# A change to a kernel

A Trainium2 kernel in raw Bass. Each change is traced through the code before it is run; then its result is given, and at the end why.

## The inputs

From the reference program:

~~~python
D_MODEL = 2048
BATCH = 1
SEQ = 512
DEPTH = 1
CHUNK = 64
N_BRANCH = 4
BRANCH_W = D_MODEL // 4
GMLP_BLOCK = 128
GMLP_GROUPS = 4
GMLP_GW = BRANCH_W // GMLP_GROUPS
HEAD_DIM = 64
N_Q_HEADS = BRANCH_W // HEAD_DIM
N_KV_HEADS = 2
Q_PER_KV = N_Q_HEADS // N_KV_HEADS
WINDOW = 128
WIN_CHUNKS = WINDOW // CHUNK
POOL_WINDOWS = (2, 4, 8, 16)
POOL_GROUPS = 4
POOL_GW = BRANCH_W // POOL_GROUPS
POOL_OUT_GW = D_MODEL // POOL_GROUPS
CONV_W = 31
D_FF = -(-8 * D_MODEL // (3 * 256)) * 256
IN_A = 2 * BRANCH_W
IN_B_Q = N_Q_HEADS * HEAD_DIM
IN_B_KV = N_KV_HEADS * HEAD_DIM
IN_B = IN_B_Q + 2 * IN_B_KV
IN_C = BRANCH_W
IN_D = 2 * BRANCH_W
D_IN = IN_A + IN_B + IN_C + IN_D
NEG = float(np.finfo(np.float32).min)
kernel_name = "hybrid_gated_parallel_mixers_chunk_causal"
_drawn_inputs = setup_inputs
def setup_inputs(seed: int = 0) -> dict:
    key = jax.random.key(seed)
    ks = jax.random.split(key, 32)
    L, D = DEPTH, D_MODEL
    def nrm(k, shape, scale):
        return jax.random.normal(k, shape, jnp.float32) * scale
    def gain(k, shape):
        return 1.0 + nrm(k, shape, 0.05)
    return {
        "x": nrm(ks[0], (BATCH, SEQ, D), 1.0),
        "norm_mix_pre": gain(ks[1], (L, D)),
        "norm_mix_post": gain(ks[2], (L, D)),
        "norm_ffn_pre": gain(ks[3], (L, D)),
        "norm_ffn_post": gain(ks[4], (L, D)),
        "w_in": nrm(ks[5], (L, D, D_IN), D ** -0.5),
        "a_vnorm_g": gain(ks[6], (L, BRANCH_W)),
        "a_vnorm_b": nrm(ks[7], (L, BRANCH_W), 0.02),
        "a_w_s": nrm(ks[8], (L, GMLP_GROUPS, GMLP_BLOCK, GMLP_BLOCK), GMLP_BLOCK ** -0.5),
        "a_b_s": gain(ks[9], (L, GMLP_GROUPS, GMLP_BLOCK)),
        "a_w_out": nrm(ks[10], (L, BRANCH_W, D), BRANCH_W ** -0.5),
        "b_sinks": nrm(ks[11], (L, N_Q_HEADS), 0.5),
        "b_w_out": nrm(ks[12], (L, BRANCH_W, D), BRANCH_W ** -0.5),
        "c_w_map": nrm(ks[13], (L, POOL_GROUPS, POOL_GW, POOL_OUT_GW), POOL_GW ** -0.5),
        "c_scale": gain(ks[14], (L, D)),
        "d_w_dw": nrm(ks[15], (L, CONV_W, BRANCH_W), CONV_W ** -0.5),
        "d_b_dw": nrm(ks[16], (L, BRANCH_W), 0.02),
        "d_ln_g": gain(ks[17], (L, BRANCH_W)),
        "d_ln_b": nrm(ks[18], (L, BRANCH_W), 0.02),
        "d_w_out": nrm(ks[19], (L, BRANCH_W, D), BRANCH_W ** -0.5),
        "w_gate": nrm(ks[20], (L, N_BRANCH, D, D), D ** -0.5),
        "b_gate": nrm(ks[21], (L, N_BRANCH, D), 0.02),
        "w_o": nrm(ks[22], (L, D, D), D ** -0.5),
        "w_ffn_in": nrm(ks[23], (L, D, 2 * D_FF), D ** -0.5),
        "w_ffn_out": nrm(ks[24], (L, D_FF, D), D_FF ** -0.5),
    }
def setup_inputs(seed=0):
    import zlib
    import numpy as np
    out = dict(_drawn_inputs(seed))
    spreads = {}
    factors = {'a_vnorm_g': 3.343,
     'a_vnorm_b': 8.0,
     'a_b_s': 3.03,
     'b_sinks': 8.0,
     'd_b_dw': 3.766,
     'd_ln_g': 2.732,
     'd_ln_b': 8.0,
     'b_gate': 8.0}
    for name, (base, spread) in spreads.items():
        noise = np.random.default_rng([zlib.crc32(name.encode()), seed]).standard_normal(out[name].shape)
        drawn = base * np.exp(spread * noise) if base else spread * noise
        out[name] = __import__('jax').numpy.asarray(drawn.astype(out[name].dtype))
    for name, factor in factors.items():
        out[name] = (out[name] * factor).astype(out[name].dtype)
    return out
~~~

## The kernel

This version passes the check below. Parts that the changes do not touch are left out, as marked.

~~~python
from contextlib import ExitStack
import numpy as np
import concourse.bass as bass
from concourse import mybir
F32 = mybir.dt.float32
F16 = mybir.dt.float16
I32 = mybir.dt.int32
ALU = mybir.AluOpType
ACT = mybir.ActivationFunctionType
AX = mybir.AxisListType
P = 128
D = 2048
S = 512
HS = S // 2
KT = D // P
KP = KT // 2
# ... lines 17 to 19 left out
DFF = 5632
FT = DFF // P
# ... lines 22 to 36 left out
WSCALE = 256.0
UNSCALE = 1.0 / WSCALE
UW = KP * P
STAGES, RING = 8, 4
SU = 7
N_IN = 13
PAIRS = KT // 2
C_D, C_B, C_AV, C_AU, C_C = 0, 4, 7, 9, 11
BRANCHES = (3, 1, 0, 2)
PLAIN_O, PLAIN_FFN = 2, 4
PIECES = (8, 7, 7)
PIECE_AT = (0, 8, 15)
NX = len(PIECES) * PAIRS
# ... lines 50 to 55 left out
U_F = O_UNIT[PAIRS - 1] + SU
U_FS = U_F + 4 * (PLAIN_FFN - 1)
U_X = U_FS + SU * (FT - PLAIN_FFN)
U_END = U_X + SU * NX
Q_X = 4 * N_IN + 20 * PAIRS + 4 * PAIRS + 4 * FT
CS_G, CS_O = 0, 4 * (PAIRS - 1)
CS_F = CS_O + PAIRS - PLAIN_O
CS_X = CS_F + FT - PLAIN_FFN
E_G, E_O = N_IN, N_IN + 4
E_F = E_O + PAIRS
UNIT_AT, UNIT_W, UNIT_SUMS, FREED = [], [], [], []
def plain_units(widths):
    for w in widths:
        FREED.append(len(UNIT_AT) + 1)
        UNIT_AT.append(len(FREED) - 1)
        UNIT_W.append(w)
        UNIT_SUMS.append(0)
def strassen_units(cs, width=UW, order=range(7)):
    u, q = len(UNIT_AT), len(FREED)
    UNIT_AT.extend([(q, q + 2, q + 2, q, q + 1, q + 3, q + 3)[i] for i in order])
# ... lines 76 to 81 stand in the diff
    plain_units((UW,) * 4 + ((2 * P,) if b == 2 else (UW,)))
for jj in range(1, PAIRS):
    for j, b in enumerate(BRANCHES):
        strassen_units(CS_G + 4 * (jj - 1) + j)
        plain_units((2 * P,) if b == 2 else (UW,))
for _ in range(PLAIN_O):
    plain_units((UW,) * 4)
for c in range(PLAIN_O, PAIRS):
    if c >= PAIRS - 4:
        plain_units((UW,))
    assert len(UNIT_AT) == O_UNIT[c]
    strassen_units(CS_O + c - PLAIN_O)
assert len(UNIT_AT) == U_F
# ... lines 95 to 105 stand in the diff
for q in range(len(FREED)):
    slot = q % STAGES if q < Q_X else X_SLOTS[(q - Q_X) % 5]
    had = [r for r in range(max(0, q - 2 * STAGES), q) if SLOT[r] == slot]
    SLOT.append(slot)
    PREV.append(had[-1] if had else None)
    LANDS.append(16 + (LANDS[had[-1]] if had else 0))
DONE = [None] * U_END
FIRST_FFN = [(E_UNIT + [U_F + i for i in range(4)])[n] for n in (0, 4, 1, 5, 2, 3, 6, 7)]
for n, u in enumerate([u for u in range(U_F) if u not in E_UNIT] + FIRST_FFN + list(range(U_F + 4, U_END))):
    DONE[u] = n + 1
RING_UNITS = [u for u in range(U_END) if u not in E_UNIT]
# ... lines 117 to 132 left out
    def up(self):
        self.n += 1
        return self.n
    def now(self):
        return self.n
def at(base, per_turn=0, turn=None):
    return base if turn is None else turn * per_turn + base
def block_program(nc, x, w_in, w_gate, w_branch, w_c, w_o, w_ffn_in, w_ffn_out, vecs_d, rows_d, ws_d,
                  out, x2_spill, t_spill, y_spill):
    with ExitStack() as ctx:
        def sb(name, shape, dt):
            return ctx.enter_context(nc.sbuf_tensor(name, shape, dt))
        def sem(name):
            return ctx.enter_context(nc.semaphore(name))
        K2 = KT * S
        b2 = BT * S
        stage = sb("stage", [P, STAGES, UW], F32)
        wq = sb("wq", [P, RING, 2, UW], F16)
        region_t = sb("region_t", [P, K2], F32)
        region_f = sb("region_f", [P, K2 + K2 + K2 // 2 + K2], F32)
        work = sb("work", [P, 2304], F32)
        vecs = sb("vecs", [P, NV], F32)
        ident = sb("ident", [P, P], F32)
# ... lines 156 to 162 stand in the diff
        lnstat = sb("lnstat", [P, NB, 6], F32)
        lnmv = sb("lnmv", [P, NB, 2], F32)
        lnrs = sb("lnrs", [P, NB], F32)
        smax = sb("smax", [P, 2, 8], F32)
        poolfix = sb("poolfix", [P, 4, 16], F32)
        posi = sb("posi", [P, 16], I32)
        warm = sb("warm", [P, 1], F32)
# ... lines 170 to 174 left out
        H, O, E, X = 0, K2, 2 * K2, 2 * K2 + K2 // 2
# ... lines 176 to 179 left out
        t_ffn = view(region_f, H + 12 * S, 4 * S, F32, "p (u q s) -> p u q s", u=2, q=4)
# ... lines 181 to 206 left out
        h2 = merged
# ... lines 208 to 217 left out
        tset = view(region_t, 0, K2, F16, "p (q i l s) -> p q i l s", q=4, i=KP, l=2)
# ... lines 219 to 222 left out
        cb = view(work, 3 * HS, 2 * S, F32, "p (t s) -> p t s", t=2)
# ... lines 224 to 240 left out
        Q1, Q2, Q3, Q4 = 4, 5, 2, 3
        Y_BANK = 6
        x_landed = [sem(f"x_landed{i}") for i in range(PAIRS)]
        vecs_landed, rows_landed, ws_landed = sem("vecs_landed"), sem("rows_landed"), sem("ws_landed")
        landed = [sem(f"landed{i}") for i in range(STAGES)]
        res_landed = [sem(f"res_landed{i}") for i in range(2)]
        x2_spilled, x2_landed = sem("x2_spilled"), [sem(f"x2_landed{i}") for i in range(4)]
        out_stored = sem("out_stored")
        t_spilled, y_spilled, y_landed = sem("t_spilled"), sem("y_spilled"), [sem(f"y_landed{i}") for i in range(2)]
        t_back = [[sem(f"t_back{p}_{q}") for q in range(4)] for p in range(3)]
        consts_ready, ident_zero, ident_ready, posi_ready = (
# ... lines 252 to 257 stand in the diff
        x_squared, sq_ready, sq_used = sem("x_squared"), sem("sq_ready"), sem("sq_used")
        sum_ready, rms_ready, rinv_ready = sem("sum_ready"), sem("rms_ready"), sem("rinv_ready")
        irms_ready, rinv_copied = sem("irms_ready"), sem("rinv_copied")
        h_hi, h_lo, rinv_scaled = sem("h_hi"), sem("h_lo"), sem("rinv_scaled")
        gate_open, qk_hi, gelu_ready, gate_scaled = sem("gate_open"), sem("qk_hi"), sem("gelu_ready"), sem("gate_scaled")
        mix_scaled = sem("mix_scaled")
        glu_ready = sem("glu_ready")
        conv_added, csq_added = sem("conv_added"), sem("csq_added")
        conv_done, mean_done, centered, csq_ready, var_done, cstd_ready, cnorm_ready, silu_ready, d_hi, d_lo = (
            sem(n) for n in ("conv_done", "mean_done", "centered", "csq_ready", "var_done",
                             "cstd_ready", "cnorm_ready", "silu_ready", "d_hi", "d_lo"))
        vt_done, vt_ready, s_done, s_used, s_shift, exp_ready, prob_ready, pt_done, pt_ready = (
            sem(n) for n in ("vt_done", "vt_ready", "s_done", "s_used", "s_shift", "exp_ready",
                             "prob_ready", "pt_done", "pt_ready"))
        pv_done, b_hi, b_lo = sem("pv_done"), sem("b_hi"), sem("b_lo")
        qk_lo, vt_lo, pt_lo = sem("qk_lo"), sem("vt_lo"), sem("pt_lo")
        av_done, av_used, lnvar_ready, lnstd_ready, vn_ready, sv_done, au_ready, a_hi, a_lo = (
            sem(n) for n in ("av_done", "av_used", "lnvar_ready", "lnstd_ready", "vn_ready",
                             "sv_done", "au_ready", "a_hi", "a_lo"))
        win_ready, win_used, c_hi, c_lo = (
            sem(n) for n in ("win_ready", "win_used", "c_hi", "c_lo"))
        y_used, merged_ready, m_hi, m_lo = (
            sem(n) for n in ("y_used", "merged_ready", "m_hi", "m_lo"))
        osq_ready, osq_used, osum_ready = sem("osq_ready"), sem("osq_used"), sem("osum_ready")
        tail_sq, y_dve = sem("tail_sq"), sem("y_dve")
        x2_ready, x2sq_used, f_gate, f_silu, f_ready, f_hi, f_lo, y_scaled, y_pool, y_sum, y_act = (
            sem(n) for n in ("x2_ready", "x2sq_used", "f_gate", "f_silu", "f_ready", "f_hi", "f_lo",
                             "y_scaled", "y_pool", "y_sum", "y_act"))
        fs_made, fs_hi, fs_lo, fscale_ready, mean2_ready = (
            sem(n) for n in ("fs_made", "fs_hi", "fs_lo", "fscale_ready", "mean2_ready"))
        p1_kept, y_made, y_kept = sem("p1_kept"), sem("y_made"), sem("y_kept")
        act_step, dve_step, pool_step = sem("act_step"), sem("dve_step"), sem("pool_step")
# ... lines 290 to 298 left out
        def _(sp):
            def load(q, src, width=UW):
                if PREV[q] is not None:
                    sp.wait_ge(lo_ready, FREED[PREV[q]])
                sp.dma_start(stage[:, SLOT[q], 0:width], src).then_inc(landed[SLOT[q]], 16)
# ... lines 304 to 347 left out
            def load_x(n, j):
                w = PIECES[n % 3] * P
# ... lines 350 to 357 left out
            last = U_X - SU
            for j in range(4):
                load_x(0, j)
            sp.wait_ge(t_spilled, 16 * PIECE_AT[2])
            sp.wait_ge(unit_done, U_FS)
            bring_sums(1, 3)
            load_x(1, 0)
            sp.wait_ge(unit_done, DONE[last + 1])
            bring_sums(0, 3)
            sp.wait_ge(unit_done, DONE[last + 2])
            bring_sums(0, 1)
            spill_sums(FP - 2)
            sp.wait_ge(unit_done, DONE[last + 3])
            bring_sums(0, 2)
            sp.wait_ge(unit_done, DONE[last + 4])
            bring_sums(0, 0)
            bring_sums(1, 1)
            sp.wait_ge(unit_done, DONE[last + 5])
            bring_sums(1, 2)
            load_x(1, 1)
            sp.wait_ge(unit_done, DONE[last + 6])
# ... lines 379 to 391 left out
            def bring_x2(r, u):
                sp.wait_ge(x2_spilled, 128)
                sp.wait_ge(unit_done, DONE[u])
                some = slice(8 * (r % 2), 8 * (r % 2) + 8)
                sp.dma_start(x2b[:, r // 2, some, :], x2_spill[:, r // 2, some, :]).then_inc(x2_landed[r], 16)
            for n in range(3, NX):
                u = U_X + SU * (n - 1)
                for j in range(4):
                    load_x(n, j)
                    if n % 3 == 1 and j == 2:
                        c = n // 3 - 1
                        sp.wait_ge(y_kept, 2 * c + 2)
                        sp.dma_start(y_spill[:, 2 * c:2 * c + 2, :], cb).then_inc(y_spilled, 16)
# ... lines 405 to 410 left out
            sp.wait_ge(unit_done, DONE[U_END - 2 * SU - 1])
            sp.wait_ge(y_spilled, 16 * (PAIRS - 1))
            sp.dma_start(ffn[:, 0:12, :], y_spill[:, 0:12, :]).then_inc(y_landed[0], 16)
            sp.wait_ge(unit_done, DONE[U_END - SU - 1])
# ... lines 415 to 435 left out
        def _(pool):
# ... lines 437 to 455 left out
            for i in range(BT):
                pool.wait_ge(gate_open, i + 1)
                nc.gpsimd.tensor_tensor(glu[:, i, :], squares[:, 2 * (i % 2), :], squares[:, 2 * (i % 2) + 1, :],
                                        ALU.mult).then_inc(glu_ready, 1)
            pool.wait_ge(evicted1, C_C + 2)
            for g in range(BT):
# ... lines 462 to 464 left out
                for k in range(g + 1):
# ... lines 466 to 468 left out
                    step.up()
                    last = nc.gpsimd.tensor_tensor(dst[:, d:S], src[:, d:S], src[:, 0:S - d], ALU.add)
                    last.then_inc(pool_step, 1)
                    pool.wait_ge(pool_step, step.up())
# ... lines 473 to 478 stand in the diff
                    nc.gpsimd.memset(std[:, :], 0.0).then_inc(pool_step, 1)
                    pool.wait_ge(pool_step, step.up())
                    for b in range(PAIRS):
                        pool.wait_ge(sq_ready, b + 1)
                        nc.gpsimd.tensor_tensor(std[:, :], std[:, :], squares[:, 2 * (b % 2), :], ALU.add).then_inc(pool_step, 1)
# ... lines 484 to 489 stand in the diff
                    pool.wait_ge(sum_ready, 2)
                nc.gpsimd.memset(std[:, :], 0.0).then_inc(pool_step, 1)
                pool.wait_ge(pool_step, step.up())
                for p in range(PAIRS):
                    for t in range(2):
# ... lines 495 to 498 left out
                        nc.gpsimd.tensor_tensor(std[:, :], std[:, :], src, ALU.add).then_inc(osq_used, 1)
# ... lines 500 to 502 left out
            for i, first, n, half in POOL_ADDS:
                pool.wait_ge(y_scaled, i + 1)
                some = x2_part(first, n, half)
                nc.gpsimd.tensor_tensor(some, some, part(ffn, first, n, half), ALU.add).then_inc(y_pool, 1)
        @block.scalar
# ... lines 508 to 515 stand in the diff
                    dst = wq_e[:, E_UNIT.index(u), 0, 0:UNIT_W[u]]
                elif 4 <= u < 8:
                    dst = wq_t[:, u - 4, 0, 0:UNIT_W[u]]
                else:
                    dst = wq[:, WSLOT[u], 0, 0:UNIT_W[u]]
                    if u >= RING:
                        act.wait_ge(unit_done, DONE[WPREV[u]])
                nc.scalar.activation(dst, stage[:, SLOT[q], 0:UNIT_W[u]], ACT.Copy, scale=WSCALE).then_inc(hi_ready, 1)
            def hi_chunk(n):
                for q in range(4 * n, 4 * n + 4):
                    act.wait_ge(landed[q % STAGES], 16 * (q // STAGES + 1))
                act.wait_ge(unit_done, DONE[4 * (n - 2) + 3])
                dst = (wq_t if n % 2 else wq)[:, :, 0, :]
                nc.scalar.activation(dst, stage[:, 4 * (n % 2):4 * (n % 2) + 4, :], ACT.Copy, scale=WSCALE).then_inc(hi_ready, 4)
            def mean_root(src, n, eps, done, value, ready):
                act.wait_ge(done, value)
                nc.scalar.activation(std[:, :], src, ACT.Sqrt, scale=1.0 / n, bias=eps).then_inc(ready, 1)
            def norm_root(i, src, done, value, eps=RMS_EPS):
                act.wait_ge(done, value)
# ... lines 535 to 686 left out
            def keep_product(u, cs, i):
                act.wait_ge(unit_done, DONE[u])
                if cs >= 1:
                    act.wait_ge(c_read, 3 * (cs - 1) + (3, 3, 2)[i])
                nc.scalar.activation(copies[:, i, :], psum[:, Q1, 0:HS], ACT.Copy).then_inc(copied, 1)
# ... lines 692 to 802 left out
            def t_high_ffn(i):
                act.wait_ge(t_made, 2 * KP + i + 1)
                nc.scalar.activation(tset[:, :, i, 0, :], t_ffn[:, i % 2, :, :], ACT.Copy).then_inc(t_hi, 1)
            def silu(j):
                act.wait_ge(f_gate, j + 1)
                nc.scalar.activation(cb[:, 0, :], cb[:, 0, :], ACT.Silu, scale=UNSCALE).then_inc(f_silu, 1)
# ... lines 809 to 848 left out
                hi(u + 8 + i)
            def ffn_chunk(c):
                u, cs = U_FS + SU * (c - PLAIN_FFN), CS_F + c - PLAIN_FFN
                keep_product(u, cs, 1)
# ... lines 853 to 860 stand in the diff
                    f_high(c // 2 - 1)
                hi(u + 7)
                keep_product(u + 4, cs, 2)
                hi(u + 8)
                hi(u + 9)
                hi(u + 10)
            for c in range(PLAIN_FFN, FT):
                ffn_chunk(c)
            def keep_p1(c):
                act.wait_ge(unit_done, DONE[U_X + SU * (3 * c + 2) + 4])
# ... lines 871 to 873 left out
            def y_tile(c, t):
# ... lines 875 to 877 left out
                nc.scalar.activation(o_square, cb[:, t, :], ACT.Square, scale=UNSCALE).then_inc(osq_ready, 1)
# ... lines 879 to 941 left out
        def _(dve):
            step, adds = Count(), Count()
            V = nc.vector
            def lo(u):
# ... lines 946 to 953 left out
                V.scalar_tensor_tensor(out=slot[:, 1, 0:w], in0=stage[:, SLOT[q], 0:w], scalar=WSCALE,
                                       in1=slot[:, 0, 0:w], op0=ALU.mult, op1=ALU.subtract).then_inc(lo_ready, 1)
            def lo_chunk(n):
                slots = wq_t if n % 2 else wq
                dve.wait_ge(hi_ready, 4 * n + 4)
                V.scalar_tensor_tensor(out=slots[:, :, 1, :], in0=stage[:, 4 * (n % 2):4 * (n % 2) + 4, :], scalar=WSCALE,
                                       in1=slots[:, :, 0, :], op0=ALU.mult, op1=ALU.subtract).then_inc(lo_ready, 4)
            def quarters(u):
                return [stage[:, SLOT[UNIT_AT[u] + i], 0:UNIT_W[u]] for i in range(4)]
            def make_s3(u, cs):
                a, c, d, b = quarters(u)
                for q in (UNIT_AT[u], UNIT_AT[u] + 1):
                    dve.wait_ge(landed[SLOT[q]], LANDS[q])
                V.tensor_tensor(c, a, c, ALU.subtract).then_inc(sums_made, 1)
            def make_s2(u, cs):
                a, c, d, b = quarters(u)
                dve.wait_ge(lo_ready, u + 2)
                dve.wait_ge(sums_made, 4 * cs + 1)
                V.tensor_tensor(d, d, c, ALU.subtract).then_inc(sums_made, 1)
            def make_s1(u, cs):
                a, c, d, b = quarters(u)
                dve.wait_ge(sums_made, 4 * cs + 2)
                V.tensor_tensor(a, a, d, ALU.add).then_inc(sums_made, 1)
            def make_s4(u, cs):
                a, c, d, b = quarters(u)
                dve.wait_ge(lo_ready, u + 6)
                V.tensor_tensor(b, b, d, ALU.subtract).then_inc(sums_made, 1)
            def c22_c21(u, cs):
                dve.wait_ge(unit_done, DONE[u + 3])
                dve.wait_ge(copied, 3 * cs + 3)
                V.tensor_tensor(cb[:, 1, 0:HS], psum[:, Q3, 0:HS], copies[:, 2, :], ALU.add).then_inc(c_read, 1)
                V.tensor_tensor(cb[:, 1, HS:S], psum[:, Q2, 0:HS], copies[:, 2, :], ALU.add).then_inc(c_read, 1)
            def c12_c11(u, cs):
# ... lines 987 to 992 stand in the diff
                V.tensor_tensor(t[:, 0, :], t[:, 1, :], t[:, 0, :], ALU.subtract).then_inc(dve_step, 1)
                dve.wait_ge(dve_step, step.up())
                V.tensor_tensor(t[:, 1, :], t[:, 1, :], t[:, 2, :], ALU.subtract).then_inc(dve_step, 1)
                dve.wait_ge(dve_step, step.up())
                V.tensor_tensor(t[:, 3, :], t[:, 3, :], t[:, 1, :], ALU.subtract).then_inc(t_made, 1)
            def t_low(i, t, done):
                dve.wait_ge(t_hi, done)
                V.tensor_tensor(tset[:, :, i, 1, :], t, tset[:, :, i, 0, :], ALU.subtract).then_inc(t_lo, 1)
# ... lines 1001 to 1007 left out
            for v0, v1 in ((V_POST, V_FPRE), (V_FPOST, V_BG)):
                V.tensor_scalar(vecs[:, v0:v1], vecs[:, v0:v1], UNSCALE, None, ALU.mult).then_inc(cs_ready, 1)
# ... lines 1010 to 1022 left out
            def x_low(b):
                for k in (2 * b, 2 * b + 1):
                    dve.wait_ge(h_hi, k + 1)
                    hk = tile_set(h, k)
                    V.scalar_tensor_tensor(out=hk[:, :, 1, :], in0=x_in[:, k, :].rearrange("p (h s) -> p h s", h=2),
                                           scalar=vecs[:, V_PRE + k:V_PRE + k + 1], in1=hk[:, :, 0, :],
                                           op0=ALU.mult, op1=ALU.subtract).then_inc(h_lo, 1)
            def add_squares(b):
# ... lines 1031 to 1033 left out
                V.tensor_tensor(x_squares[:, 0, :, :], x_squares[:, 0, :, :], x_squares[:, SQ_SLOT[b], :, :],
                                ALU.add).then_inc(sq_used, 1)
# ... lines 1036 to 1353 left out
            def gate(jj, j):
                u, cs = U_G + GU * (jj - 1) + (SU + 1) * j, CS_G + 4 * (jj - 1) + j
                following = (u + SU + 1, cs + 1) if cs + 1 < CS_O else None
# ... lines 1357 to 1411 left out
            def o_chunk(c):
                u, cs = O_UNIT[c], CS_O + c - PLAIN_O
                v = O_UNIT[c + 1] if c + 1 < PAIRS else U_F
                following = (v, cs + 1) if c + 1 < PAIRS else None
# ... lines 1416 to 1444 left out
            def add_x(k, n):
                dve.wait_ge(mix_scaled, k + n)
                V.tensor_tensor(res[:, k:k + n, :], res[:, k:k + n, :], mix[:, k:k + n, :], ALU.add).then_inc(x2_ready, n)
# ... lines 1448 to 1450 left out
            def h2_low(k):
# ... lines 1452 to 1454 left out
                V.scalar_tensor_tensor(out=hk[:, :, 1, :], in0=res[:, k, :].rearrange("p (h s) -> p h s", h=2),
                                       scalar=vecs[:, V_FPRE + k:V_FPRE + k + 1], in1=hk[:, :, 0, :],
                                       op0=ALU.mult, op1=ALU.subtract).then_inc(h_lo, 1)
# ... lines 1458 to 1476 left out
            def evict_ffn(c):
# ... lines 1478 to 1481 left out
                dve.wait_ge(unit_done, DONE[last - 2 if c >= 2 else last])
                V.tensor_tensor(cb[:, 0, :], psum[:, bank, :], rinv_sb[:, :], ALU.mult).then_inc(f_gate, 1)
            def f_product(c):
                if c < PLAIN_FFN:
                    dve.wait_ge(unit_done, DONE[U_F + 4 * c - 1 if c else E_UNIT[3]])
                    up = psum[:, FFN_BANK[c] + 1, :]
                else:
                    dve.wait_ge(c_read, 3 * (CS_F + c - PLAIN_FFN) + 2)
                    up = cb[:, 1, :]
                dve.wait_ge(f_silu, c + 1)
                if c >= 4:
# ... lines 1493 to 1499 stand in the diff
                dve.wait_ge(f_ready, 2 * i + 2)
                dve.wait_ge(f_hi, i + 1)
                V.tensor_tensor(f[:, i, :, 1, :], t[:, 2:5, :], f[:, i, :, 0, :], ALU.subtract).then_inc(f_lo, 1)
            def f_sum(i):
                f_sum_321(i)
                f_sum_4(i)
            def f_sum_321(i):
                t = f_pair[i % 2]
                dve.wait_ge(f_lo, i + 1)
                V.tensor_tensor(t[:, 2, :], t[:, 1, :], t[:, 2, :], ALU.subtract).then_inc(dve_step, 1)
                dve.wait_ge(dve_step, step.up())
                V.tensor_tensor(t[:, 0:2, :], t[:, 3, :].unsqueeze(1).to_broadcast([P, 2, HS]), t[:, 1:3, :],
                                ALU.subtract).then_inc(fs_made, 1)
            def f_sum_4(i):
                t = f_pair[i % 2]
                dve.wait_ge(fs_made, 2 * i + 1)
                V.tensor_tensor(t[:, 3, :], t[:, 4, :], t[:, 1, :], ALU.subtract).then_inc(fs_made, 1)
            def f_sums_low(i):
                dve.wait_ge(fs_hi, i + 1)
# ... lines 1519 to 1525 stand in the diff
            lo(u)
            lo(u + 1)
            x_sums(0)
# ... lines 1529 to 1534 left out
            inverse_root(3, beside_root)
            V.tensor_copy(rinv_sb[:, :], rinv).then_inc(rinv_copied, 1)
            V.tensor_reduce(fscale[:, 0:1], psum[:, 7, NB:2 * NB], AX.X, ALU.add).then_inc(dve_step, 1)
            dve.wait_ge(dve_step, step.up())
# ... lines 1539 to 1550 stand in the diff
            x_sums(3)
            lo(u + 3)
            x_low(3)
            evict_ffn(1)
# ... lines 1555 to 1565 left out
            f_sums_low(0)
            x_low(6)
            evict_ffn(2)
            x_sums(7)
# ... lines 1570 to 1594 stand in the diff
                if c % 2:
                    f_sums_low(c // 2 - 1)
# ... lines 1597 to 1604 stand in the diff
                c12_c11(u, cs)
                dve.wait_ge(c_read, 3 * cs + 3)
                V.tensor_tensor(cb[:, 0, :], cb[:, 0, :], rinv_sb[:, :], ALU.mult).then_inc(f_gate, 1)
                lo(u + 10)
            for c in range(PLAIN_FFN, FT):
                ffn_chunk(c)
            def y_sums(c, part):
                b = 4 * (c % 2)
                if part == 0:
                    dve.wait_ge(unit_done, DONE[U_X + SU * (3 * c + 2) + 4])
                    dve.wait_ge(p1_kept, c + 1)
                    V.tensor_tensor(copies[:, 0, :], psum[:, b, HS:S], copies[:, 1, :], ALU.add).then_inc(dve_step, 1)
                    dve.wait_ge(dve_step, step.up())
                    V.tensor_tensor(copies[:, 2, :], psum[:, b + 2, 0:HS], copies[:, 0, :], ALU.add).then_inc(dve_step, 1)
                    V.tensor_tensor(copies[:, 0, :], psum[:, b + 1, 0:HS], copies[:, 0, :], ALU.add).then_inc(dve_step, 1)
# ... lines 1620 to 1623 left out
                    V.tensor_tensor(cb[:, 1, :].rearrange("p (h s) -> p h s", h=2),
                                    psum[:, b + 1, :].rearrange("p (h s) -> p h s", h=2),
                                    copies[:, 2, :].unsqueeze(1).to_broadcast([P, 2, HS]), ALU.add).then_inc(y_made, 1)
                else:
                    dve.wait_ge(unit_done, DONE[U_X + SU * (3 * c + 2) + 6])
                    V.tensor_tensor(cb[:, 0, :].rearrange("p (h s) -> p h s", h=2),
# ... lines 1630 to 1636 stand in the diff
                make_s4(u, cs)
                if n == 0:
                    f_product(FT - 1)
                if following:
                    make_s3(*following)
# ... lines 1642 to 1645 left out
                if following:
# ... lines 1647 to 1651 left out
                if following:
                    lo(u + 8)
                    make_s2(*following)
                    make_s1(*following)
                    lo(u + 9)
                if n % 3 == 2:
                    y_sums(n // 3, 1)
# ... lines 1659 to 1665 stand in the diff
                lo(u + 6)
                dve.wait_ge(unit_done, DONE[u + 2])
                dve.wait_ge(p1_kept, c + 1)
                V.tensor_tensor(copies[:, 0, :], psum[:, b, HS:S], copies[:, 1, :], ALU.add).then_inc(dve_step, 1)
                dve.wait_ge(unit_done, DONE[u + 3])
                dve.wait_ge(dve_step, step.up())
                V.tensor_tensor(copies[:, 2, :], psum[:, b + 2, 0:HS], copies[:, 0, :], ALU.add).then_inc(dve_step, 1)
                dve.wait_ge(dve_step, step.up())
                dve.wait_ge(y_spilled, 16 * c)
                V.tensor_tensor(cb[:, 1, HS:S], psum[:, b + 1, HS:S], copies[:, 2, :], ALU.add).then_inc(y_made, 1)
                dve.wait_ge(unit_done, DONE[u + 4])
                V.tensor_tensor(cb[:, 0, HS:S], psum[:, b + 3, HS:S], copies[:, 1, :], ALU.add).then_inc(y_made, 1)
                dve.wait_ge(unit_done, DONE[u + 5])
                V.tensor_tensor(cb[:, 1, 0:HS], psum[:, b + 1, 0:HS], copies[:, 2, :], ALU.add).then_inc(y_made, 1)
                V.tensor_tensor(copies[:, 0, :], psum[:, b + 1, 0:HS], copies[:, 0, :], ALU.add).then_inc(dve_step, 1)
                last_root(1)
                dve.wait_ge(dve_step, step.up())
                dve.wait_ge(unit_done, DONE[u + 6])
                V.tensor_tensor(cb[:, 0, 0:HS], psum[:, b + 3, 0:HS], copies[:, 0, :], ALU.add).then_inc(y_made, 1)
# ... lines 1685 to 1688 left out
            def scale_y(i):
# ... lines 1690 to 1699 left out
                V.tensor_tensor(part(ffn, first, 4, half), part(ffn, first, 4, half),
                                r.unsqueeze(1).to_broadcast([P, 4, HS]), ALU.mult).then_inc(y_scaled, 1)
            def add_x2(i):
# ... lines 1703 to 1705 left out
                V.tensor_tensor(x2_part(first, n, half), x2_part(first, n, half), part(ffn, first, n, half),
                                ALU.add).then_inc(y_dve, 1)
# ... lines 1708 to 1718 left out
        def _(pe):
# ... lines 1720 to 1918 left out
            def product(u, bank, x, start):
                for i in range(KP):
                    last = three_half(bank, wq[:, WSLOT[u]], i * P, x(i), start and i == 0, i == KP - 1)
                last.then_inc(unit_done, 1)
            def strassen(s, u, cs, first=False, units=0, chunks=0, turn=None):
                pe.wait_ge(lo_ready, at(u + 1, units, turn))
                if not first:
                    pe.wait_ge(copied, at(3 * cs, 3 * chunks, turn))
                product(u, Q1, lambda i: s[:, 1, 0, i], True)
                pe.wait_ge(lo_ready, at(u + 2, units, turn))
                if not first:
                    pe.wait_ge(c_read, at(3 * cs - 1, 3 * chunks, turn))
                product(u + 1, Q2, lambda i: tset[:, 3, i], True)
                pe.wait_ge(lo_ready, at(u + 3, units, turn))
                pe.wait_ge(copied, at(3 * cs + 1, 3 * chunks, turn))
                product(u + 2, Q1, lambda i: tset[:, 1, i], False)
                pe.wait_ge(lo_ready, at(u + 4, units, turn))
                if not first:
                    pe.wait_ge(c_read, at(3 * cs, 3 * chunks, turn))
                product(u + 3, Q3, lambda i: tset[:, 2, i], True)
                pe.wait_ge(lo_ready, at(u + 5, units, turn))
                pe.wait_ge(copied, at(3 * cs + 2, 3 * chunks, turn))
                product(u + 4, Q1, lambda i: tset[:, 0, i], False)
                pe.wait_ge(lo_ready, at(u + 6, units, turn))
                product(u + 5, Q4, lambda i: s[:, 1, 1, i], True)
# ... lines 1944 to 1949 stand in the diff
            pe.wait_ge(h_hi, 1)
            keep_clock(4)
            first_chunk()
            second_chunk()
# ... lines 1954 to 1961 left out
            for j in range(4):
# ... lines 1963 to 1969 left out
                pe.wait_ge(lo_ready, u + 5)
# ... lines 1971 to 1980 left out
            def pair_stage(jj, first=False):
                for j in range(4):
                    u, cs = U_G + GU * (jj - 1) + (SU + 1) * j, CS_G + 4 * (jj - 1) + j
                    strassen(h, u, cs, first and j == 0)
                    pe.wait_ge(lo_ready, u + SU + 1)
# ... lines 1986 to 2008 left out
            for c in (2, 3):
                u = U_F + 4 * (c - 1)
                if c == 3:
                    pe.wait_ge(f_ready, 1)
                plain_tile(u, 0, h2, wq, bank=FFN_BANK[c])
                plain_tile(u + 2, 1, h2, wq, bank=FFN_BANK[c])
            pe.wait_ge(t_lo, 3 * KP)
# ... lines 2016 to 2022 stand in the diff
                for i in range(n):
                    xi = x(i)
                    mm(to, w[:, 0, i * P:i * P + P], xi[:, 0, :], start=first and i == 0, stop=False, skip_group_check=True)
                    mm(to, w[:, 0, i * P:i * P + P], xi[:, 1, :], start=False, stop=False, skip_group_check=True)
                    done = mm(to, w[:, 1, i * P:i * P + P], xi[:, 0, :], start=False, stop=last and i == n - 1,
                              skip_group_check=True)
                done.then_inc(unit_done, 1)
            def x_piece(n):
                c, p = n // 3, n % 3
                u, b, pairs, k = U_X + SU * n, 4 * (c % 2), PIECES[p], PIECE_AT[p]
                def inputs(j, of):
                    pe.wait_ge(lo_ready, u + j + 1)
# ... lines 2035 to 2038 left out
                if n == 0:
                    pe.wait_ge(f_ready, PLAIN_FFN)
# ... lines 2041 to 2050 left out
                if n == 0:
                    pe.wait_ge(c_read, 3 * CS_X)
# ... lines 2053 to 2058 left out
            def last_piece():
                c, u, b, pairs, k = PAIRS - 1, U_END - SU, 4 * ((PAIRS - 1) % 2), PIECES[2], PIECE_AT[2]
                pe.wait_ge(lo_ready, u + 1)
                half_product(u, b, 0, pairs, lambda i: f[:, k + i, 0], False, True)
                pe.wait_ge(lo_ready, u + 2)
                half_product(u + 1, b + 1, 1, pairs, lambda i: sums_tile(2, 3, i), False, True)
                pe.wait_ge(lo_ready, u + 3)
                half_product(u + 2, b, 1, pairs, lambda i: sums_tile(2, 1, i), False, True)
                pe.wait_ge(lo_ready, u + 4)
                half_product(u + 3, b + 2, 0, pairs, lambda i: sums_tile(2, 0, i), False, True)
                pe.wait_ge(lo_ready, u + 5)
# ... lines 2070 to 2076 left out
                pe.wait_ge(lo_ready, u + 6)
# ... lines 2078 to 2080 left out
                pe.wait_ge(lo_ready, u + 7)
# ... lines 2082 to 2113 left out
def _halves(w):
    w = w.reshape(KP, 2, P, -1, 2, P)
    return np.ascontiguousarray(w.transpose(3, 4, 1, 2, 0, 5)).reshape(-1, 4, P, UW)
def _by_k(w):
# ... lines 2118 to 2123 stand in the diff
    a = {k: np.asarray(v) for k, v in inputs.items()}
    cols = np.arange
    o_b, o_c, o_d = 2 * BW, 2 * BW + 768, 2 * BW + 768 + BW
    order = [np.r_[o_d + i * P:o_d + i * P + P, o_d + BW + i * P:o_d + BW + i * P + P] for i in range(BT)]
# ... lines 2128 to 2131 left out
    w_in = np.concatenate([_by_k(proj[:, order[:2 * P]]), _halves(proj[:, order[2 * P:]])]).reshape(-1, P, UW)
    w_gate = np.stack([_halves(a["w_gate"][0, b]) for b in BRANCHES], axis=1)
    w_gate[1:] = w_gate[1:, :, STRASSEN_ORDER]
    w_branch = np.stack([a[n][0][r].reshape(BT, P, PAIRS, 2 * P).transpose(2, 1, 0, 3).reshape(PAIRS, P, UW)
                         for n, r in (("d_w_out", cols(BW)), ("b_w_out", heads), ("a_w_out", cols(BW)))], axis=1)
    w_c = a["c_w_map"][0].reshape(BT, P, 2, 2 * P).transpose(0, 2, 1, 3).reshape(PAIRS, P, 2 * P)
    w_o = _halves(a["w_o"][0])
    w_o[PLAIN_O:] = w_o[PLAIN_O:, STRASSEN_ORDER]
    w_o = w_o.reshape(-1, P, UW)
# ... lines 2141 to 2147 stand in the diff
    w_ffn_out = np.concatenate([down[:, :, STRASSEN_ORDER, k:k + n].reshape(PAIRS, P, -1)
                                for k, n in zip(PIECE_AT, PIECES)], axis=2)
    def by_tile(v):
        return v.reshape(-1, P).T
# ... lines 2152 to 2155 left out
    x = a["x"][0].T.reshape(KT, P, S).transpose(1, 0, 2)
    ws = a["a_w_s"][0].transpose(2, 0, 1)
    arrays = {"x_t": x, "w_in_chunks": w_in, "w_gate_chunks": w_gate, "w_branch_chunks": w_branch, "w_c_chunks": w_c,
              "w_o_chunks": w_o, "w_ffn_in_chunks": w_ffn_in, "w_ffn_out_chunks": w_ffn_out,
# ... lines 2160 to 2171 left out
~~~

## The check

Each version is built for the chip and then run in the instruction-level simulator with its race detector on. The run must end, and the outputs must be finite and agree with the reference within bounds. A version can fail by a data race, a semaphore race, a deadlock, NaN or inf, wrong values, a read of memory that it has not written, or a refusal by the build. The simulator fills memory that was never written with NaN and refuses most reads of bytes that still belong to an earlier tile.

## Change 1, to the kernel above

~~~diff
--- before.py
+++ after.py
@@ -76,6 +76,12 @@
     UNIT_SUMS.extend([(0, 0, 4 * cs + 2, 4 * cs + 3, 4 * cs + 1, 0, 4 * cs + 4)[i] for i in order])
     UNIT_W.extend((width,) * SU)
     FREED.extend((u + 4, u + 5, u + 7, u + 7))
+def added_units(width=UW):
+    u, q = len(UNIT_AT), len(FREED)
+    UNIT_AT.extend((q + 1, q + 3, q, q + 3, q + 1, q + 2, q + 3))
+    UNIT_SUMS.extend((0,) * SU)
+    UNIT_W.extend((width,) * SU)
+    FREED.extend((u + 3, u + 5, u + 6, u + 7))
 for _ in range(N_IN):
     plain_units((UW,) * 4)
 for b in BRANCHES:
@@ -95,11 +101,11 @@
 for _ in range(PLAIN_FFN - 1):
     plain_units((UW,) * 4)
 for c in range(FT - PLAIN_FFN):
-    strassen_units(CS_F + c)
+    added_units()
 assert len(UNIT_AT) == U_X and len(FREED) == Q_X
 for n in range(NX - 1):
-    strassen_units(CS_X + n, PIECES[n % 3] * P)
-strassen_units(CS_X + NX - 1, PIECES[-1] * P, (0, 1, 2, 4, 5, 3, 6))
+    strassen_units(CS_F + n, PIECES[n % 3] * P)
+strassen_units(CS_F + NX - 1, PIECES[-1] * P, (0, 1, 2, 4, 5, 3, 6))
 assert len(UNIT_AT) == U_END
 X_SLOTS = (4, 5, 6, 7, 0)
 SLOT, PREV, LANDS = [], [], []
@@ -156,7 +162,7 @@
         ones = sb("ones", [P, P], F32)
         rms = sb("rms", [P, 4, NB], F32)
         irms = sb("irms", [P, 4, NB], F32)
-        fscale = sb("fscale", [P, 2], F32)
+        fscale = sb("fscale", [P, 3], F32)
         mean2 = sb("mean2", [P, NB], F32)
         rinv_sb = sb("rinv_sb", [P, S], F32)
         std = sb("std", [P, S], F32)
@@ -252,6 +258,7 @@
             sem("consts_ready"), sem("ident_zero"), sem("ident_ready"), sem("posi_ready"))
         cs_ready, wst_masked = sem("cs_ready"), sem("wst_masked")
         hi_ready, lo_ready, sums_made, unit_done = sem("hi_ready"), sem("lo_ready"), sem("sums_made"), sem("unit_done")
+        cd_added, quarters_added = sem("cd_added"), sem("quarters_added")
         copied, c_read, sig_ready, sig_used = sem("copied"), sem("c_read"), sem("sig_ready"), sem("sig_used")
         t_made, t_hi, t_lo, v_made = sem("t_made"), sem("t_hi"), sem("t_lo"), sem("v_made")
         evicted0, evicted1 = sem("evicted0"), sem("evicted1")
@@ -473,6 +480,26 @@
                     src = dst
                 pool.wait_ge(posi_ready, 2)
                 nc.gpsimd.tensor_tensor(src[:, 0:16], src[:, 0:16], poolfix[:, g, :], ALU.mult).then_inc(win_ready, 1)
+            def add_quarter(c, u, i, done):
+                q = UNIT_AT[u]
+                nc.gpsimd.dma_start(stage[:, SLOT[q], :], w_ffn_in[4 * c + i], accum_op=ALU.add).then_inc(done, 16)
+            def sum_cd(c):
+                u = U_FS + SU * (c - PLAIN_FFN) + 1
+                q = UNIT_AT[u]
+                pool.wait_ge(landed[SLOT[q]], LANDS[q])
+                add_quarter(c, u, 0, cd_added)
+            def add_quarters():
+                sum_cd(PLAIN_FFN)
+                for c in range(PLAIN_FFN, FT):
+                    u = U_FS + SU * (c - PLAIN_FFN)
+                    pool.wait_ge(lo_ready, u + 1)
+                    add_quarter(c, u + 4, 3, quarters_added)
+                    pool.wait_ge(lo_ready, u + 2)
+                    add_quarter(c, u + 3, 1, quarters_added)
+                    pool.wait_ge(lo_ready, u + 4)
+                    add_quarter(c, u + 6, 2, quarters_added)
+                    if c + 1 < FT:
+                        sum_cd(c + 1)
             for phase in range(2):
                 if phase == 1:
                     pool.wait_ge(osum_ready, 1)
@@ -484,6 +511,7 @@
                         pool.wait_ge(pool_step, step.up())
                         nc.gpsimd.tensor_tensor(std[:, :], std[:, :], squares[:, 2 * (b % 2) + 1, :], ALU.add).then_inc(x2sq_used, 1)
                         pool.wait_ge(x2sq_used, b + 1)
+                    add_quarters()
                 if phase == 0:
                     pool.wait_ge(m_lo, KT)
                 else:
@@ -508,8 +536,13 @@
         def _(act):
             def hi(u):
                 q = UNIT_AT[u]
+                c, i = (u - U_FS) // SU, (u - U_FS) % SU
                 if UNIT_SUMS[u]:
                     act.wait_ge(sums_made, UNIT_SUMS[u])
+                elif U_FS <= u < U_X and i == 1:
+                    act.wait_ge(cd_added, 16 * (c + 1))
+                elif U_FS <= u < U_X and i in (3, 4, 6):
+                    act.wait_ge(quarters_added, 48 * c + (48 if i == 6 else 32))
                 else:
                     act.wait_ge(landed[SLOT[q]], LANDS[q])
                 if u in E_UNIT:
@@ -853,8 +886,8 @@
                 hi(u + 4)
                 silu(c - 1)
                 hi(u + 5)
-                keep_product(u + 2, cs, 0)
                 hi(u + 6)
+                keep_product(u + 3, cs, 0)
                 if c % 2:
                     f_sums_high(c // 2 - 1)
                 else:
@@ -987,6 +1020,16 @@
                 dve.wait_ge(unit_done, DONE[u + 6])
                 V.tensor_tensor(cb[:, 0, :].rearrange("p (h s) -> p h s", h=2), psum[:, Q3:Q4 + 1, 0:HS],
                                 copies[:, 0:2, :], ALU.add).then_inc(c_read, 1)
+            def sum_halves_signed(t):
+                V.tensor_tensor(t[:, 2, :], t[:, 2, :], t[:, 0, :], ALU.subtract).then_inc(dve_step, 1)
+                dve.wait_ge(dve_step, step.up())
+                V.tensor_tensor(t[:, 0, :], t[:, 1, :], t[:, 0, :], ALU.subtract).then_inc(dve_step, 1)
+                dve.wait_ge(dve_step, step.up())
+                V.scalar_tensor_tensor(out=t[:, 1, :], in0=t[:, 2, :], scalar=-1.0, in1=t[:, 1, :],
+                                       op0=ALU.mult, op1=ALU.subtract).then_inc(dve_step, 1)
+                dve.wait_ge(dve_step, step.up())
+                V.scalar_tensor_tensor(out=t[:, 3, :], in0=t[:, 1, :], scalar=-1.0, in1=t[:, 3, :],
+                                       op0=ALU.mult, op1=ALU.subtract).then_inc(t_made, 1)
             def sum_halves(t):
                 V.tensor_tensor(t[:, 2, :], t[:, 0, :], t[:, 2, :], ALU.subtract).then_inc(dve_step, 1)
                 dve.wait_ge(dve_step, step.up())
@@ -1493,7 +1536,7 @@
                     dve.wait_ge(fs_lo, c // 2 - 1)
                 at_ = 3 if c % 2 else 1
                 V.scalar_tensor_tensor(out=f_pair[c // 2 % 2][:, at_:at_ + 2, :], in0=up.rearrange("p (h s) -> p h s", h=2),
-                                       scalar=fscale[:, 1:2], in1=cb[:, 0, :].rearrange("p (h s) -> p h s", h=2),
+                                       scalar=fscale[:, 1:2] if c < PLAIN_FFN else fscale[:, 2:3], in1=cb[:, 0, :].rearrange("p (h s) -> p h s", h=2),
                                        op0=ALU.mult, op1=ALU.mult).then_inc(f_ready, 1)
             def f_low(i):
                 t = f_pair[i % 2]
@@ -1519,7 +1562,7 @@
                 V.tensor_tensor(f_sums[:, :, 1, :], f_pair[i % 2][:, 0:4, :], f_sums[:, :, 0, :], ALU.subtract).then_inc(fs_lo, 1)
             def x_sums(i):
                 dve.wait_ge(v_made, 2 * i + 2)
-                sum_halves(t_ffn[:, i % 2])
+                sum_halves_signed(t_ffn[:, i % 2])
             def x_low(i):
                 t_low(i, t_ffn[:, i % 2], 2 * KP + i + 1)
             u = U_F + 4
@@ -1539,12 +1582,13 @@
             V.reciprocal(fscale[:, 0:1], fscale[:, 0:1]).then_inc(dve_step, 1)
             dve.wait_ge(dve_step, step.up())
             V.tensor_scalar(fscale[:, 1:2], fscale[:, 0:1], S * UNSCALE, None, ALU.mult).then_inc(fscale_ready, 1)
+            V.tensor_scalar(fscale[:, 2:3], fscale[:, 0:1], -S * UNSCALE, None, ALU.mult).then_inc(fscale_ready, 1)
             V.tensor_scalar(mean2[:, :], rms[:, 2, :], fscale[:, 0:1], None, ALU.mult).then_inc(dve_step, 1)
             dve.wait_ge(dve_step, step.up())
             V.scalar_tensor_tensor(out=mean2[:, :], in0=mean2[:, :], scalar=D * RMS_EPS * S * S, in1=mean2[:, :],
                                    op0=ALU.mult, op1=ALU.mult).then_inc(mean2_ready, 1)
             dve.wait_ge(rinv_copied, 1)
-            dve.wait_ge(fscale_ready, 1)
+            dve.wait_ge(fscale_ready, 2)
             evict_ffn(0)
             x_low(2)
             f_product(0)
@@ -1570,25 +1614,21 @@
             lo(u + 7)
             f_product(2)
             x_low(7)
-            make_s3(U_FS, CS_F)
             lo(u + 8)
             lo(u + 9)
-            make_s2(U_FS, CS_F)
-            make_s1(U_FS, CS_F)
             lo(u + 10)
             lo(u + 11)
             evict_ffn(3)
             def ffn_chunk(c):
                 u, cs = U_FS + SU * (c - PLAIN_FFN), CS_F + c - PLAIN_FFN
-                following = (u + SU, cs + 1)
                 lo(u + 4)
                 lo(u + 5)
-                make_s4(u, cs)
                 if c % 2:
                     f_sum_4(c // 2 - 1)
                 f_product(c - 1)
                 lo(u + 6)
-                make_s3(*following)
+                if c + 1 == FT:
+                    make_s3(U_X, CS_F)
                 lo(u + 7)
                 dve.wait_ge(f_ready, c)
                 c22_c21(u, cs)
@@ -1597,8 +1637,9 @@
                 else:
                     f_low(c // 2 - 1)
                 lo(u + 8)
-                make_s2(*following)
-                make_s1(*following)
+                if c + 1 == FT:
+                    make_s2(U_X, CS_F)
+                    make_s1(U_X, CS_F)
                 lo(u + 9)
                 if c % 2 == 0:
                     f_sum_321(c // 2 - 1)
@@ -1630,7 +1671,7 @@
                                     psum[:, b + 3, :].rearrange("p (h s) -> p h s", h=2),
                                     copies[:, 0:2, :], ALU.add).then_inc(y_made, 1)
             def x_piece(n):
-                u, cs = U_X + SU * n, CS_X + n
+                u, cs = U_X + SU * n, CS_F + n
                 following = (u + SU, cs + 1) if n + 1 < NX else None
                 lo(u + 4)
                 lo(u + 5)
@@ -1659,7 +1700,7 @@
                 if following:
                     lo(u + 10)
             def last_piece():
-                c, u, cs, b = PAIRS - 1, U_END - SU, CS_X + NX - 1, 4 * ((PAIRS - 1) % 2)
+                c, u, cs, b = PAIRS - 1, U_END - SU, CS_F + NX - 1, 4 * ((PAIRS - 1) % 2)
                 lo(u + 4)
                 lo(u + 5)
                 make_s4(u, cs)
@@ -1944,6 +1985,26 @@
                 pe.wait_ge(lo_ready, at(u + 7, units, turn))
                 pe.wait_ge(c_read, at(3 * cs + 1, 3 * chunks, turn))
                 product(u + 6, Q3, lambda i: s[:, 0, 1, i], False)
+            def strassen_added(s, u, cs, units, chunks, turn):
+                pe.wait_ge(lo_ready, at(u + 1, units, turn))
+                pe.wait_ge(copied, at(3 * cs, 3 * chunks, turn))
+                product(u, Q1, lambda i: s[:, 1, 0, i], True)
+                pe.wait_ge(lo_ready, at(u + 2, units, turn))
+                pe.wait_ge(c_read, at(3 * cs, 3 * chunks, turn))
+                product(u + 1, Q3, lambda i: tset[:, 2, i], True)
+                pe.wait_ge(lo_ready, at(u + 3, units, turn))
+                product(u + 2, Q2, lambda i: tset[:, 3, i], True)
+                pe.wait_ge(lo_ready, at(u + 4, units, turn))
+                pe.wait_ge(copied, at(3 * cs + 1, 3 * chunks, turn))
+                product(u + 3, Q1, lambda i: tset[:, 1, i], False)
+                pe.wait_ge(lo_ready, at(u + 5, units, turn))
+                pe.wait_ge(copied, at(3 * cs + 2, 3 * chunks, turn))
+                product(u + 4, Q1, lambda i: tset[:, 0, i], False)
+                pe.wait_ge(lo_ready, at(u + 6, units, turn))
+                product(u + 5, Q4, lambda i: s[:, 1, 1, i], True)
+                pe.wait_ge(lo_ready, at(u + 7, units, turn))
+                pe.wait_ge(c_read, at(3 * cs + 1, 3 * chunks, turn))
+                product(u + 6, Q3, lambda i: s[:, 0, 1, i], False)
             pe.wait_ge(consts_ready, 4)
             pe.wait_ge(ident_ready, 1)
             keep_clock(14)
@@ -2016,7 +2077,7 @@
             pe.wait_ge(f_ready, 3)
             with pe.Fori(0, (FT - PLAIN_FFN) // 4) as turn:
                 for c in range(4):
-                    strassen(h2, U_FS + SU * c, CS_F + c, False, 4 * SU, 4, turn)
+                    strassen_added(h2, U_FS + SU * c, CS_F + c, 4 * SU, 4, turn)
             def half_product(u, bank, half, n, x, first, last):
                 to = psum[:, bank, half * HS:half * HS + HS]
                 w = wq[:, WSLOT[u]]
@@ -2118,6 +2179,7 @@
     w = w.reshape(4, 4, P, -1, 2, P)
     return np.ascontiguousarray(w.transpose(3, 0, 2, 1, 4, 5)).reshape(-1, 4, P, UW)
 STRASSEN_ORDER = [0, 2, 3, 1]
+ADDED_ORDER = [3, 0, 1, 2]
 def kernel(**inputs):
     from concourse import bacc
     from concourse.bass_utils import run_bass_kernel_spmd
@@ -2141,7 +2203,7 @@
     gu = np.concatenate([np.r_[j * P:j * P + P, DFF + j * P:DFF + j * P + P] for j in range(FT)])
     up = a["w_ffn_in"][0][:, gu]
     w_ffn_in = _halves(up)
-    w_ffn_in[PLAIN_FFN:] = w_ffn_in[PLAIN_FFN:, STRASSEN_ORDER]
+    w_ffn_in[PLAIN_FFN:] = w_ffn_in[PLAIN_FFN:, ADDED_ORDER]
     w_ffn_in[:2] = _by_k(up[:, :4 * P])
     w_ffn_in = w_ffn_in.reshape(-1, P, UW)
     down = a["w_ffn_out"][0].reshape(FP, 2, P, PAIRS, 2, P).transpose(3, 2, 4, 1, 0, 5).reshape(PAIRS, P, 4, FP, P)
~~~

### Trace

**Step 1, hunks in order.**
- `added_units`: new UNIT_AT and FREED maps, no UNIT_SUMS.
- FFN chunks use `added_units`; the X pieces renumber from CS_F.
- `fscale` widens to 3 columns.
- New semaphores `cd_added` and `quarters_added`.
- Pool: accumulating DMAs into `stage`, called in phase 1.
- `hi` waits on the new semaphores.
- ACT: `hi(u + 6)` comes before `keep_product(u + 3, cs, 0)`.
- DVE: `sum_halves_signed`; `f_product` uses `fscale[:, 2:3]`; `x_sums` uses the signed form; second `fscale_ready` increment.
- DVE: the make_s calls leave the FFN chunks, except those for U_X.
- PE: `strassen_added` reads tset in the order 2, 3, 1, 0.
- Host: `ADDED_ORDER = [3, 0, 1, 2]`.

**Step 2, weight algebra.** Name the original quarters a, b, c, d (0 to 3). ADDED_ORDER puts d, a, b, c at q to q+3. The units then use:
- u: a, from q+1.
- u+1: c+d, from q+3 plus index 0.
- u+2: d, from q.
- u+3: c+d+a, adding index 1.
- u+4: a+c, from q+1 plus index 3.
- u+5: b, from q+2.
- u+6: a+b+c+d, adding index 2.

The old forms were s2=c+d-a, s3=a-c, s4=a+b-c-d. Do the signs fit? Flipping c and d gives s2=-(a+c+d), s3=a+c, s4=a+b+c+d, with the c+d and d products negated. So t1, t2, t3 must be negated and t0 kept. The signed code gives t2'=t2-t0, t0'=t1-t0, t1'=-t2'-t1, t3'=-t1'-t3, which are exactly those signs. Quarters c and d are the up half of `gu`, so up comes out negated, and `-S * UNSCALE` in `fscale[:, 2:3]` restores it. `fscale_ready` is waited at 2. The algebra holds.

**Step 3, slot release.** q is last read by u+2 (FREED u+3), q+1 by u+4 (u+5), q+2 by u+5 (u+6), q+3 by u+6 (u+7). The extend lists exactly those, in slot order. Index UNIT_AT[u]=q+1 and the rest stay inside the four slots.

**Step 4, accumulating DMAs.** Could one overlap a reader or another write? `sum_cd` waits `landed[SLOT[q]]` for q+3. The add for u+4 waits `lo_ready, u + 1`, after both reads of a. The add for u+3 waits `u + 2`, after unit u+1. The add for u+6 waits `u + 4`, after unit u+3, whose `hi` itself waited for 48c+32. So at most two adds share `quarters_added` in flight, and the wait for 32 needs all of both. That respects the Trainium skill's DMA page: only the full count shows that data landed. The u+6 add raises it to 48c+48 alone, and the next chunk's first add needs lo of u+7, behind `hi(u + 6)`. The same page gives accumulation to GpSimd's software path, so the issuing engine is legal. No semaphore race here.

**Step 5, engine ordering and deadlock.** On a middle chunk ACT runs `hi(u+8)`, `hi(u+9)`, `hi(u+10)` after `keep_product(u + 4, cs, 2)`. `hi(u+8)` needs cd_added, whose DMA needs only lo of u+3 and landed data. `hi(u+10)` needs lo(u+8), which DVE issues after `c22_c21`; that needs the third copy, earlier on ACT. `hi(u + 6)` needs lo of u+3 and, through wq, unit u+2, which waits on no copy of this chunk. No cycle appears in the printed lines. Part of the sync queue's FFN loads is left out, so its interleaving is not judged.

On Pool, `add_quarters()` follows the square loop in phase 1; the next work is the `std` memset for the output sums, needed only later.

**Step 6, PSUM.** Unit u+1 now opens Q3 (bank 2) with `c_read, 3*cs`, after the previous c12_c11. Q2 and Q4 follow under the same wait. Q1 is overwritten after `copied, 3*cs`; u+3 accumulates after copy 3cs+1 and u+4 after 3cs+2. ACT's copies come in the order u, u+3, u+4, matching. Unit u+6 waits c_read 3cs+1, the read of Q3. `c22_c21` waits DONE[u+3], which covers u+1 and u+2. Counts agree. The turn adds 28 units, a multiple of RING=4.

**Step 7, readers of tset moved: who overwrites it?** The tset view is all of region_t: 4·8·2·256 = 16384 fp16, which equals K2=8192 fp32. In the old `strassen`, u+1 read tset 3, u+2 tset 1, u+3 tset 2, u+4 tset 0. The unchanged sync code at the last FFN chunk, with `last = U_X - SU`, runs:
- `DONE[last + 1]`, then `bring_sums(0, 3)`
- `DONE[last + 2]`, then `bring_sums(0, 1)`
- `DONE[last + 3]`, then `bring_sums(0, 2)`
- `DONE[last + 4]`, then `bring_sums(0, 0)`

The second arguments 3, 1, 2, 0 follow the old reading order one for one. Piece 0 has 8 pairs, just one tset quarter (8 × 2 × 256). The body of `bring_sums` is left out, but those waits have an evident purpose: each DMA refills the tset quarter whose last product just ended.

In the new order, u+1 is `tset[:, 2, i]`, u+2 is `tset[:, 3, i]`, u+3 is `tset[:, 1, i]`. After DONE[last+1], tset 3 has not yet been read by unit last+2. The DMA into it may start while that product reads. After DONE[last+2], tset 1 is still to be read by unit last+3. Only quarters 2 and 0 remain protected.

**Step 8, does another wait order it?** Before `bring_sums(0, 3)` the sync queue passes `load_x(1, 0)`. Its X slot is X_SLOTS[4]=0, and Q_X=420, so its predecessor is q=416 with FREED last+3: lo of unit last+2 is made, which says nothing about PE finishing that product. `t_spilled` concerns spills only. On the PE side `strassen_added` waits on lo_ready, copied and c_read, none incremented by those DMAs. The pair is unordered, and the DMA can land under the matmul's moving read.

**Step 9, the rest.** The X pieces renumber sums and c counts consistently: UNIT_SUMS from CS_F+n, `x_piece` with CS_F+n, and make_s3/s2/s1 for U_X with CS_F. PE's `c_read, 3 * CS_X` still counts 40 FFN chunks, as c_read still rises there.

**Step 10, forecast.** Algebra, accumulation and counters hold. The stale sync waits leave tset 3 and tset 1 overwritten by DMAs not ordered after their new readers. The race detector should report a data race at the last FFN chunk, before any comparison of values. The remaining doubt is the unseen destination in `bring_sums`.

Verdict before the run: it fails with a data race (chance of passing: 6 in 100).

### Result

The version failed with a data race.

~~~text
RaceCondition: Single-core race (core 0)
WRITE(region_t) without proper synchronization with prior op READ(region_t) which is PE instruction #15441, but this WRITE is only synchronized with PE instructions through #15438. The current op is SDMA packets on HWDGE queue of SP (qSPDynamicHW) engines 0,1,2,3,4,5,6,7,8,9,10,11,12,13,14,15 (#467 on engine 0).
Prior Instruction I-20470 :  PE Matmult out=[dt.float32@psum_set+2560:[[4096, 128], [1, 256]]] in=[dt.float16@region_t_set+12288:[[16384, 128], [1, 256]], dt.float16@wq_set+3072:[[8192, 128], [1, 128]]] start_tensor_calc=False stop_tensor_calc=False tile_size=(128, 128) tile_position=(0, 0) 
Current Instruction I-964 :  SP DMACopy wait:S[unit_done]>=637 out=[dt.float32@region_t_set+6144:[[8192, 128], [1, 2048]]] in=[dt.float32@t_spill_set+16896:[[22528, 128], [1, 2048]]] queue=qSPDynamicHW mode=Copy oob_is_err=True cce_op=AluOpType.bypass single_packet=False ant_dge_precooked=True  update:S[t_back0_3]+=16
  Fil
~~~

## Trying a fix

Step 7 found it. The write waits for `unit_done` 637, which is `DONE[last + 1]`, and `bring_sums(0, 3)` fills fp32 6144 of `region_t`; the read at fp16 12288 is the same quarter, in unit `last + 2` (bank 5, `Q2`). Refills must follow the order 2, 3, 1, 0.

~~~diff
--- before.py
+++ after.py
@@ -371,10 +371,10 @@
             load_x(1, 0)
             sp.wait_ge(unit_done, DONE[last + 1])
+            bring_sums(0, 2)
+            sp.wait_ge(unit_done, DONE[last + 2])
             bring_sums(0, 3)
-            sp.wait_ge(unit_done, DONE[last + 2])
-            bring_sums(0, 1)
             spill_sums(FP - 2)
             sp.wait_ge(unit_done, DONE[last + 3])
-            bring_sums(0, 2)
+            bring_sums(0, 1)
             sp.wait_ge(unit_done, DONE[last + 4])
             bring_sums(0, 0)
~~~

Each refill of `region_t` now waits for the unit that reads its quarter last: 2, 3, 1, then 0. No count or space changes, and `t_back` has one semaphore for each quarter, so reordered arrivals are likely harmless. The left-out waits of the X pieces, and wrong values hidden behind the race, remain the risk. The weight and sign algebra recounts correctly, so a pass is likely. Chance of passing: 86 in 100.

The patched version passed the check.

The run confirms that waits in the new reading order remove the reported race and that no second fault shows in the simulator; the patched version was not run on a chip. The patch cures the fault for quarters 3 and 1. Quarter 2 is now refilled as soon as its reader, unit `last + 1`, is done, at `DONE[last + 1]`, where it waited for `DONE[last + 3]` before. So no order is added beyond need, and nothing of the change is given up. The order 2, 3, 1, 0 is not itself required: a refill in another order is as safe when its wait covers the last reader of its quarter. That the moved arrivals at `t_back` are harmless rested on left-out lines. Quarter 1's hunk was not tested alone.

## Why change 1 failed

The rule comes from the code and the message: a refill of a quarter of `tset` must wait for the product that reads that quarter last. Before the change, `strassen` read the quarters in the order 3, 1, 2, 0, the same order as the refills, so each wait on `DONE` covered its reader. A chip could be harmed, since no semaphore holds the DMA back from bytes the matmul still reads; the wrong values themselves were not run.

The trace in hindsight. The forecast was right, by the real cause. Step 7 decided it, by setting the refill order beside the new reading order. Step 8 ruled out other orderings, with q=416 correctly giving `FREED` last+3. Both hold.

Steps 7 and 8 inferred the target of `bring_sums`, whose body is left out; the message settles it for `bring_sums(0, 3)`, as a 2048-element write per partition into quarter 3. The second pair, quarter 1 against unit last+3, was not named by the message; the patched version moves its wait too. The passing run also clears, for the simulator only, the sign algebra, accumulating DMAs, PSUM counts and absence of deadlock in steps 2 to 6.

To carry over. When a change reorders the products that read the parts of a shared buffer, recheck every queue that refills those parts on a progress count such as `unit_done`: each wait must cover the unit that now reads that part last.
